# A change to a kernel

A Trainium2 kernel in Tile. Each change is traced through the code before it is run; then its result is given, and at the end why.

## The inputs

From the reference program:

~~~python
D_MODEL = 1024
BATCH = 1
SEQ = 256
DEPTH = 2
GRID_W = 64
CTX_LEN = 256
D_MIX = D_MODEL
N_HEADS_MLA = 8
QK_NOPE_DIM = 64
QK_ROPE_DIM = 32
QK_HEAD_DIM = QK_NOPE_DIM + QK_ROPE_DIM
V_HEAD_DIM = 64
Q_LORA_RANK = 384
KV_LORA_RANK = 256
D_ATTN = N_HEADS_MLA * V_HEAD_DIM
D_CONV = D_MIX // 4
CONV_WIDTH = 31
D_POOL = D_MIX // 4
POOL_WINDOWS = (2, 4, 8, 16)
POOL_GROUP_DIM = D_POOL // len(POOL_WINDOWS)
ROPE_THETA = 10000.0
Q_BLOCK = 128
OFF_Q = 0
OFF_KV = OFF_Q + Q_LORA_RANK
OFF_KR = OFF_KV + KV_LORA_RANK
OFF_CONV = OFF_KR + QK_ROPE_DIM
OFF_POOL = OFF_CONV + 2 * D_CONV
D_IN = OFF_POOL + D_POOL
N_GROUPS = 4
EXPERTS_PER_GROUP = 8
N_EXPERTS = N_GROUPS * EXPERTS_PER_GROUP
TOP_K_IN_GROUP = 2
D_EXPERT = D_MODEL // 4
LN_EPS = 1e-5
RMS_EPS = 1e-6
DEEPNORM_ALPHA = (2 * DEPTH) ** 0.25
DEEPNORM_BETA = (8 * DEPTH) ** -0.25
kernel_name = "hymba_mla_conformer_pool_hmoe_diffusion_trunk"
~~~

The reference program's inputs, by name, type and shape:

~~~text
x: float32 [1, 256, 1024]
c: float32 [1, 1024]
ctx: float32 [1, 256, 1024]
c_ctx: float32 [1024]
w_ada: float32 [2, 1024, 6144]
b_ada: float32 [2, 6144]
w_in: float32 [2, 1024, 1440]
g_q: float32 [2, 384]
w_uq: float32 [2, 384, 768]
g_kv: float32 [2, 256]
w_ukv: float32 [2, 256, 1024]
conv_w: float32 [2, 31, 256]
conv_b: float32 [2, 256]
conv_ln_g: float32 [2, 256]
conv_ln_b: float32 [2, 256]
pool_w: float32 [2, 4, 64, 64]
pool_scale: float32 [2, 256]
w_out: float32 [2, 1024, 1024]
ln1_g: float32 [2, 1024]
ln1_b: float32 [2, 1024]
w_router_group: float32 [2, 1024, 4]
b_router_group: float32 [2, 4]
w_router_expert: float32 [2, 1024, 32]
b_router_expert: float32 [2, 32]
w_gate: float32 [2, 32, 1024, 256]
w_up: float32 [2, 32, 1024, 256]
w_down: float32 [2, 32, 256, 1024]
ln2_g: float32 [2, 1024]
ln2_b: float32 [2, 1024]
~~~

## The kernel

This version passes the check below. Parts that the changes do not touch are left out, as marked.

~~~python
import math
from contextlib import ExitStack
import concourse.bass as bass
import concourse.tile as tile
from concourse import mybir
from concourse.bass import ds
from concourse._compat import with_exitstack
FT = mybir.dt.float32
FR = mybir.dt.float32r
BF = mybir.dt.bfloat16
I32 = mybir.dt.int32
AF = mybir.ActivationFunctionType
OP = mybir.AluOpType
AX = mybir.AxisListType
D = 1024
L = 2
E = 32
NG, EG = 4, 8
H = 8
DE = 256
LN_EPS, RMS_EPS = 1e-5, 1e-6
ALPHA = (2 * L) ** 0.25
QSCALE = 1.0 / math.sqrt(96.0)
CAP = 64
RING = 6
FILL = ((0, 1, 1, 1, 1, 3), (4, 0, 0, 0))
PA = (0, 1)
VP = (4, 7, 9)
@with_exitstack
def trunk(ctx: ExitStack, tc: tile.TileContext, a, out, dbg=None, cap=CAP):
    nc = tc.nc
    V, S, G, T = nc.vector, nc.scalar, nc.gpsimd, nc.tensor
    MP = bass.MemoryType.PSUM
    def dump(name, ap):
        if dbg is not None and name in dbg:
            nc.gpsimd.dma_start(dbg[name], ap)
    per = ctx.enter_context(tc.tile_pool(name="per", bufs=1))
    ring = ctx.enter_context(tc.tile_pool(name="ring", bufs=RING))
    dr = ctx.enter_context(tc.tile_pool(name="dr", bufs=1, space=bass.MemoryType.DRAM))
    plan = []
    def ada_src(l, sec):
        w = a["w_ada"][l, :, sec * D:(sec + 1) * D].rearrange("(p j) c -> p j c", j=8)
        for jp in range(4):
            plan.append((("ada", l, sec, jp), w[:, 2 * jp:2 * jp + 2, :], (2, D)))
    def in_src(l):
        w = a["w_in"][l].rearrange("(p j) c -> p j c", j=8)
        for n, c0 in (("a", 672), ("g", 928), ("p", 1184)):
            plan.append(((n, l), w[:, :, c0:c0 + 256], (8, 256)))
    def inq_src(l):
        w = a["w_in"][l].rearrange("(p j) c -> p j c", j=8)
        for h in range(2):
            plan.append((("q", l, h), w[:, 4 * h:4 * h + 4, 0:384], (4, 384)))
    def ink_src(l):
        w = a["w_in"][l].rearrange("(p j) c -> p j c", j=8)
        for h in range(2):
            plan.append((("k", l, h), w[:, 4 * h:4 * h + 4, 384:672], (4, 288)))
    def uq_src(l):
        w = a["uq"][l].rearrange("(p j) c -> p j c", j=3)
        for h in range(2):
            plan.append((("uq", l, h), w[:, :, 512 * h:512 * h + 512], (3, 512)))
    def ukv_src(l):
        plan.append((("ukv", l), a["w_ukv"][l].rearrange("(p j) c -> p j c", j=2), (2, 1024)))
    def out_src(l):
        w = a["w_out"][l].rearrange("(b p) c -> p b c", p=128)
        for hf in range(2):
            for bb in (1, 0):
                plan.append((("out", l, hf, bb), w[:, 4 * bb:4 * bb + 4, 512 * hf:512 * hf + 512], (4, 512)))
    def exp_src(l):
        for i in range(E // 2):
            for nm, src in (("wg", "w_gate"), ("wu", "w_up")):
                for s in range(2):
                    plan.append(((nm, l, 2 * i + s),
                                 a[src][l, 2 * i + s].rearrange("(p j) c -> p j c", j=8), (8, 256)))
            for s in range(2):
                plan.append((("wd", l, 2 * i + s),
                             a["w_down"][l, 2 * i + s].rearrange("(p j) c -> p j c", j=2), (2, 1024)))
# ... lines 77 to 94 left out
    issued, done_n, live = [0], [0], {}
    turn, spare = [0], []
    def pump():
        while issued[0] < len(plan) and issued[0] < done_n[0] + RING + len(spare):
# ... lines 99 to 106 left out
            else:
                t = ring.tile([128, 2048], FT, tag="ring", name="ring")
# ... lines 109 to 112 left out
    def get(key):
        assert key in live, key
        return live[key]
    def done(key):
        assert plan[done_n[0]][0] == key, (key, plan[done_n[0]][0])
        del live[key]
        done_n[0] += 1
        pump()
    cpk = per.tile([128, 17], FT, name="cpk")
# ... lines 122 to 124 left out
    x = per.tile([128, 4, D], FT, name="x")
    cst = per.tile([128, 1154], FT, name="cst")
    def first_loads():
        for t in range(4):
            nc.sync.dma_start(x[:, t, :], a["x" if t < 2 else "ctx"][0, 128 * (t % 2):128 * (t % 2) + 128, :])
# ... lines 130 to 134 left out
    def small(l):
        rw = per.tile([128, 4, 256], FT, tag="rpack", name="rpack")
        nc.scalar.dma_start(rw, a["rpack"][l])
        pk = per.tile([128, 655], FT, tag="ppack", name="ppack")
        nc.scalar.dma_start(pk, a["ppack"][l])
        P = {"gq": pk[:, 0:3], "gkv": pk[:, 3:5], "prm": pk[:, 5:75].rearrange("p (b k) -> p b k", b=2),
             "plw": pk[:, 75:331].rearrange("p (b c) -> p b c", b=2),
             "wr": pk[:, 331:619].rearrange("p (j c) -> p j c", j=8), "brb": pk[:, 619:655], "rows": rw}
        return P
    iot = per.tile([128, 512], FT, name="iot")
    G.iota(iot, pattern=[[1, 512]], base=1, channel_multiplier=0, allow_small_or_imprecise_dtypes=True)
    tokid = per.tile([128, 4], FT, name="tokid")
    G.iota(tokid, pattern=[[128, 4]], base=1, channel_multiplier=1, allow_small_or_imprecise_dtypes=True)
    ident = per.tile([128, 128], FT, name="ident")
    V.tensor_scalar(ident, iot[:, :128], tokid[:, 0:1], None, op0=OP.is_equal)
    identr = per.tile([128, 128], FR, name="identr")
    V.tensor_scalar(identr, iot[:, :128], tokid[:, 0:1], None, op0=OP.is_equal)
    upper = per.tile([128, 128], BF, name="upper")
    V.tensor_scalar(upper, iot[:, :128], tokid[:, 0:1], None, op0=OP.is_gt)
    ones = per.tile([128, 128], BF, name="ones")
    V.memset(ones, 1.0)
    scw = per.tile([128, 8, 38], FT, name="scw")
    V.memset(scw, 0.0)
    sg = per.tile([128, 2, 8], FT, name="sg")
    S.activation(sg, cv, AF.Tanh, scale=0.5)
    V.scalar_tensor_tensor(sg, sg, 1.0, cv, op0=OP.add, op1=OP.mult)
    for s in range(2):
        V.tensor_scalar(scw[:, :, 6 + s], sg[:, s, :], 0.5, None, op0=OP.mult)
    d4 = per.tile([128, 4], FT, name="d4")
    G.iota(d4, pattern=[[-1, 4]], base=4, channel_multiplier=0, allow_small_or_imprecise_dtypes=True)
    d8 = per.tile([128, 8], FT, name="d8")
    G.iota(d8, pattern=[[-1, 8]], base=8, channel_multiplier=0, allow_small_or_imprecise_dtypes=True)
    caps = per.tile([128, 7], FT, name="caps")
    G.iota(caps, pattern=[[cap, 7]], base=cap, channel_multiplier=0, allow_small_or_imprecise_dtypes=True)
    nhalf = per.tile([128, 8], FT, name="nhalf")
    V.memset(nhalf, -0.5)
    def rsqrt(dst, src, n):
        G.tensor_tensor(dst, src, nhalf[:, :n], op=OP.pow)
    def big(tag, shape, dt, name):
        return per.tile(shape, dt, tag=tag, name=name)
    def blocks(tag, n, m, dt, name):
        na = (2048 if tag[0] == "c" else 3072) // m
        out_ = []
        for part, k in (("a", min(n, na)), ("b", n - na)):
            if k > 0:
                t = big(tag + part, [128, k, m], dt, name + part)
                out_ += [t[:, i, :] for i in range(k)]
        return out_
    PLACE = {1: (0, 0), 4: (0, 1), 2: (0, 2), 5: (0, 3), 0: (1, 0), 3: (1, 1)}
# ... lines 184 to 186 left out
    def ada_mm(l, sec, ps, j0, j1):
        k = PLACE[sec][1]
        for jq in range(j0, j1):
            w = get(("ada", l, sec, jq))
            for jj in range(2):
                j = 2 * jq + jj
                for q in range(4):
                    T.matmul(ps[32 * q:32 * q + 32, :256], scw[:, j, 6 - 2 * k:38 - 2 * k],
                             w[:, jj, q * 256:q * 256 + 256], start=(j == 0), stop=(j == 7),
                             skip_group_check=True, tile_position=(0, 32 * q))
            done(("ada", l, sec, jq))
    def ada_add(l, sec, ps):
        kind = PLACE[sec][0]
        if (l, kind) not in raw:
            raw[l, kind] = per.tile([128, 256], FT, name=f"raw{l}{kind}")
            V.tensor_copy(raw[l, kind], ps[:, :256])
        else:
            V.tensor_tensor(raw[l, kind], raw[l, kind], ps[:, :256], op=OP.add)
    def ada(l, sec, psum):
        ps = psum()
        ada_mm(l, sec, ps, 0, 4)
        ada_add(l, sec, ps)
    def ada_scales(l, rows, e):
        A = per.tile([128, 256], FT, tag="Arow", name="Arow", bufs=1)
        e.tensor_tensor(A, raw[l, 0], rows[:, 0, :], op=OP.add)
        e.tensor_scalar(A, A, onecol, None, op0=OP.add)
        e.tensor_tensor(A, A, rows[:, 2, :], op=OP.mult)
        return A
    def ada_rows(l, rows):
        A = per.tile([128, 256], FT, tag="Arow", name="Arow", bufs=1)
        B = per.tile([128, 256], FT, tag="Brow", name="Brow", bufs=1)
        V.scalar_tensor_tensor(A, raw[l, 0], onecol, rows[:, 0, :], op0=OP.add, op1=OP.add)
        V.tensor_tensor(B, A, rows[:, 3, :], op=OP.mult)
        V.tensor_tensor(B, B, raw[l, 1], op=OP.add)
        V.tensor_tensor(B, B, rows[:, 1, :], op=OP.add)
        V.tensor_tensor(A, A, rows[:, 2, :], op=OP.mult)
        return A, B
    def ada_channels(A, B):
        out_ = []
        for src in (A, B):
            t = per.tile([128, 8, 32], FT, tag="chan", name="chan", bufs=2)
            V.transpose(t, src.rearrange("p (pl j) -> p j pl", j=8))
            out_.append(t)
        return out_
    def row_split(r, pool):
        hi = pool.tile([128, 256], FR, tag="rhl", name="rh", bufs=2)
        lo = pool.tile([128, 256], FR, tag="rhl", name="rl", bufs=2)
        S.activation(hi, r, AF.Copy)
        V.tensor_tensor(lo, r, hi.bitcast(FT), op=OP.subtract)
        return hi, lo
    def bcast(ps, hl, r, q0, nq):
        for q in range(nq):
            sel = identr[:, 32 * (q0 + q) + r:32 * (q0 + q) + r + 1].to_broadcast([128, 128])
            for k in range(2):
                T.matmul(ps[:, q * 256:q * 256 + 256], sel, hl[k], start=(k == 0), stop=(k == 1),
                         skip_group_check=True)
    def row_to_all(dst, src, r, q0, nq):
        v = src.rearrange("(q r) c -> r q c", r=32)[r:r + 1, q0:q0 + nq]
        nc.sync.dma_start(dst.rearrange("p (q c) -> p q c", q=nq), v.to_broadcast([128, nq, 256]))
    def stats_chain(st, mv, rstd, nmr):
        V.bn_aggr(mv, st)
        V.tensor_scalar(rstd, mv[:, 1:2], LN_EPS, None, op0=OP.add)
        rsqrt(rstd, rstd, 1)
        V.scalar_tensor_tensor(nmr, mv[:, 0:1], -1.0, rstd, op0=OP.mult, op1=OP.mult)
    def mixing(l, P, norm):
        nq = 4 if l == 0 else 2
        NQ = 128 * nq
        ns = nq // 2
        with ExitStack() as cs:
            sb = cs.enter_context(tc.tile_pool(name=f"A{l}", bufs=1, reuse_waits="tile"))
            pp = cs.enter_context(tc.tile_pool(name=f"PA{l}", bufs=8, space=MP, reuse_waits="tile"))
            def psum():
                return pp.tile([128, 512], FT, tag="p", name="p")
            def t2(dt, n=512):
                return sb.tile([128, n], dt, tag="t2", name="t2", bufs=11)
            def wtile(dt):
                return sb.tile([128, 1024], dt, tag="w", name="w", bufs=4)
            lo_n = [0]
            def wsplit(src, n, eng=None):
                hv, lv = (wtile(FR)[:, :n].rearrange("p (a b) -> p a b", a=src.shape[1]) for _ in range(2))
                h_, l_ = (v if len(src.shape) == 3 else v.rearrange("p a (b c) -> p a b c", b=src.shape[2])
                          for v in (hv, lv))
                S.activation(h_, src, AF.Copy)
                lo_n[0] += 1
                (eng or (V if lo_n[0] % 2 else G)).tensor_tensor(l_, src, h_.bitcast(FT), op=OP.subtract)
                return hv, lv
            def mm3(ps, lh, ll, rh, rl, start, stop):
                T.matmul(ps, lh, rh, start=start, stop=False, skip_group_check=True)
                T.matmul(ps, lh, rl, start=False, stop=False, skip_group_check=True)
                T.matmul(ps, ll, rh, start=False, stop=stop, skip_group_check=True)
# ... lines 277 to 291 left out
            hw = per.tile([128, 2, 33], FT, name="hw", tag="hw")
            V.tensor_scalar(hw[:, :, 0:31], prm[:, :, 0:31], 0.5, None, op0=OP.mult)
            V.tensor_scalar(hw[:, :, 31:33], prm[:, :, 32:34], 0.5, None, op0=OP.mult)
            A_, B_ = ada_rows(l, rows)
# ... lines 296 to 324 left out
            def proj_block(src, c):
                wh, wl = wsplit(src[:, :, c * 128:(c + 1) * 128], 1024)
                ps = psum()
                for j in range(8):
                    T.matmul(ps[:, :NQ], wh[:, j, :], hTh[j][:, :NQ], start=(j == 0), stop=False)
                    T.matmul(ps[:, :NQ], wh[:, j, :], hTl[j][:, :NQ], start=False, stop=False)
                    T.matmul(ps[:, :NQ], wl[:, j, :], hTh[j][:, :NQ], start=False, stop=(j == 7))
                return ps
# ... lines 333 to 352 left out
            def conv_taps(b, k0, k1):
                acc = accs[b][:, :NQ].rearrange("p (s c) -> p s c", c=256)
                for k in range(k0, k1):
                    uk = us[b][:, k:k + 542].rearrange("p (s c) -> p s c", c=271)[:, :ns, :256]
                    if k == 0:
                        V.tensor_scalar(acc, uk, hw[:, b, 0:1], prm[:, b, 31:32], op0=OP.mult, op1=OP.add)
                    else:
                        V.scalar_tensor_tensor(acc, uk, hw[:, b, k:k + 1], acc, op0=OP.mult, op1=OP.add)
            pus = [pu_[:, b, :544] for b in range(2)]
            W = 544 if l == 0 else 272
# ... lines 363 to 413 left out
            def rms_T(pss, width, nj, g, dst=None):
                nb = len(pss)
                ss = sb.tile([128, 4], FT, tag="ss", name="ss", bufs=2)
# ... lines 417 to 441 left out
            kr = sb.tile([128, 4, 32], FT, tag="kr", name="kr")
# ... lines 443 to 469 left out
            kt2 = sb.tile([128, 4, 512], FT, tag="kt2", name="kt2")
            KT = [cv1[1][:, 512 * k:512 + 512 * k] for k in range(4)] + [kt2[:, k, :] for k in range(4)]
            QT = [cv0[k][:, o + NQ * e:o + NQ * e + NQ] for k, o in ((1, 0), (0, 1024), (0, 0), (1, 1024))
# ... lines 473 to 486 left out
            def k_pair(hp):
                ps = psum()
                cols = slice(128 * hp, 128 * hp + 128)
                for j in range(2):
                    for n, (x1, x2) in enumerate(((wkh, kT[j][0]), (wkh, kT[j][1]), (wkl, kT[j][0]))):
                        T.matmul(ps, x1[:, j, cols], x2, start=(j == 0 and n == 0), stop=(j == 1 and n == 2))
                S.activation(KT[2 * hp][0:64, :], ps[0:64, :], AF.Copy)
                V.tensor_copy(KT[2 * hp + 1][64:128, :], ps[64:128, :])
# ... lines 495 to 519 left out
            cst = sb.tile([128, 4, 6], FT, tag="cst", name="cst")
            cmv = sb.tile([128, 4, 2], FT, tag="cmv", name="cmv")
            crs = sb.tile([128, 4], FT, tag="crs", name="crs")
# ... lines 523 to 552 left out
            PS, PN, PT = {}, {}, {}
            sm = sb.tile([128, 8, 3, 4], FT, tag="sm", name="sm")
# ... lines 555 to 646 left out
            def bc_row(src, r, dst=None):
                tl = dst or [t2(FT) for _ in range(2)]
                for hf in range(2):
                    row_to_all(tl[hf], src, r, 2 * hf, 2)
                return tl
            def to_dram(r, nm):
                d = dr.tile([128, 256], FT, tag=nm, name=nm)
                nc.sync.dma_start(d, r)
                return d
            wrs, brs = [], []
            def router(A_, B_):
                cA, cB = ada_channels(A_, B_)
                wb = sb.tile([128, ns, 324], FT, tag="wb", name="wb")
# ... lines 660 to 673 left out
            for h in range(H):
# ... lines 675 to 687 left out
                if h == 5:
                    A_, B_ = ada_rows(l, rows)
# ... lines 690 to 699 left out
            if ns == 2:
                dB = to_dram(B_, "dB")
                kt2 = sb.tile([128, 4, 512], FT, tag="kt2", name="kt2")
                ga = [bc_row(dA, SC2 + s, [kt2[:, 2 * s + k, :] for k in range(2)]) for s in range(ns)]
                be = [bc_row(dB, SC2 + s) for s in range(ns)]
            st = sb.tile([128, 4, 2, 6], FT, tag="st", name="st")
# ... lines 706 to 719 left out
            lg = per.tile([128, 4, 36], FT, tag="lg", name="lg")
            h2_, hT_ = (blocks(b, nq, D, FT, "hn") for b in ("b0", "b1"))
            def exact(t):
                h2 = x[:, t, :]
                if ns == 2:
                    h2 = h2_[t]
                    for hf in range(2):
                        cols = slice(hf * 512, (hf + 1) * 512)
                        V.tensor_tensor(h2[:, cols], x[:, t, cols], ga[t // 2][hf], op=OP.mult)
                        (G if t in PA else V).tensor_tensor(h2[:, cols], h2[:, cols], be[t // 2][hf], op=OP.add)
                S.activation(h2h[t], h2, AF.Copy)
                (G if t % 2 else V).tensor_tensor(h2l[t], h2, h2h[t].bitcast(FT), op=OP.subtract)
            for t in range(nq):
                mv = sb.tile([128, 4], FT, tag="mv", name="mv", bufs=4)
                stats_chain(st[:, t], mv[:, 0:2], mv[:, 2:3], mv[:, 3:4])
                S.activation(x[:, t, :], x[:, t, :], AF.Identity, bias=mv[:, 3:4], scale=mv[:, 2:3])
            todo = [(1, s_, j) for s_ in ((1, 0) if l == 0 else (5,)) for j in range(4)]
            held = {}
            def fill_ada(n):
                for _ in range(min(n, len(todo))):
                    l_, s_, j = todo.pop(0)
                    if j == 0:
                        held[s_] = psum()
                    ada_mm(l_, s_, held[s_], j, j + 1)
            fill_ada(FILL[l][0])
            for t in range(nq):
                hT = hT_[t]
                for c in range(2):
                    ps = psum()
                    for k in range(4):
                        T.transpose(ps[:, k * 128:(k + 1) * 128], x[:, t, 4 * c + k::8], ident)
                    o = hT[:, 512 * c:512 * c + 512]
                    S.activation(o, ps, AF.Copy)
                fill_ada(FILL[l][1 + t])
                ps = psum()
                for j in range(8):
                    T.matmul(ps[:, :36], hT[:, 128 * j:128 * j + 128], wrs[t // 2][:, j, :],
                             start=(j == 0), stop=False)
                T.matmul(ps[:, :36], ident[:ns, t // 2:t // 2 + 1].to_broadcast([ns, 128]), brs[0],
                         start=False, stop=True)
                V.tensor_copy(lg[:, t, :], ps[:, :36])
            fill_ada(FILL[l][-1])
            for t in range(nq):
                exact(t)
            nb = nq
            scr, so = t2(FT), [0]
            def rt(shape, nm):
                n = math.prod(shape)
                v = scr[:, so[0]:so[0] + n]
                so[0] += n
                if len(shape) == 2:
                    v = v.rearrange("p (a b) -> p a b", a=shape[0])
                elif len(shape) == 3:
                    v = v.rearrange("p (a b c) -> p a b c", a=shape[0], b=shape[1])
                return v
            def keep_(shape, nm, dt=FT):
                return per.tile([128] + shape, dt, tag=f"r_{nm}", name=nm)
            gl = lg[:, :nb, 0:4]
            el = lg[:, :nb, 4:36].rearrange("p b (g e) -> p b g e", g=4)
            r1 = rt([nb, 1], "r1")
            gs = rt([nb, 4], "gs")
            eq4 = rt([nb, 4], "eq4")
            g1h = rt([nb, 4], "g1h")
            psel = rt([nb, 1], "psel")
            V.tensor_reduce(r1[:, :, 0], gl, op=OP.max, axis=AX.X)
            V.tensor_tensor(gs, gl, r1.to_broadcast([128, nb, 4]), op=OP.subtract)
            V.scalar_tensor_tensor(eq4, gs, 0.0, d4[:, None, :].to_broadcast([128, nb, 4]), op0=OP.is_equal, op1=OP.mult)
            S.activation(gs, gs, AF.Exp)
            V.tensor_reduce(r1[:, :, 0], eq4, op=OP.max, axis=AX.X)
            V.tensor_tensor(g1h, eq4, r1.to_broadcast([128, nb, 4]), op=OP.is_equal)
            e84 = rt([nb, 8, 4], "e84")
            e8 = rt([nb, 8], "e8")
            V.tensor_tensor(e84, el.rearrange("p b g e -> p b e g"),
                            g1h[:, :, None, :].to_broadcast([128, nb, 8, 4]), op=OP.mult)
            V.tensor_reduce(e8, e84, op=OP.add, axis=AX.X)
            V.tensor_reduce(psel[:, :, 0], gs, op=OP.add, axis=AX.X)
            V.reciprocal(psel[:, :, 0], psel[:, :, 0])
            o, m = [], []
            d8b = d8[:, None, :].to_broadcast([128, nb, 8])
            for k in range(2):
                mk = rt([nb, 1], f"m{k}")
                ok = rt([nb, 8], f"o{k}")
                rk = rt([nb, 1], f"rk{k}")
                V.tensor_reduce(mk[:, :, 0], e8, op=OP.max, axis=AX.X)
                V.tensor_tensor(ok, e8, mk.to_broadcast([128, nb, 8]), op=OP.is_equal)
                V.tensor_tensor(ok, ok, d8b, op=OP.mult)
                V.tensor_reduce(rk[:, :, 0], ok, op=OP.max, axis=AX.X)
                V.tensor_tensor(ok, ok, rk.to_broadcast([128, nb, 8]), op=OP.is_equal)
                if k == 0:
                    V.scalar_tensor_tensor(e8, ok, -3.0e38, e8, op0=OP.mult, op1=OP.add)
                o.append(ok)
                m.append(mk)
            m8 = rt([nb, 8], "m8")
            V.tensor_tensor(m8, o[0], o[1], op=OP.add)
            g1b = g1h[:, :, :, None].to_broadcast([128, nb, 4, 8])
            Mf = t2(BF)[:, :nb * 32].rearrange("p (b g e) -> p b g e", b=nb, g=4)
            V.tensor_tensor(Mf, g1b, m8[:, :, None, :].to_broadcast([128, nb, 4, 8]), op=OP.mult)
            Mv = Mf.rearrange("p b g e -> p b (g e)")
            ps = psum()
            for t in range(nb):
                T.matmul(ps[:, t * 32:(t + 1) * 32], upper, Mv[:, t, :], start=True, stop=(t == 0),
                         skip_group_check=True)
                for t_ in range(t):
                    T.matmul(ps[:, t * 32:(t + 1) * 32], ones, Mv[:, t_, :], start=False, stop=(t_ == t - 1),
                             skip_group_check=True)
            for t in range(nb):
                T.matmul(ps[:, 128:160], ones, Mv[:, t, :], start=(t == 0), stop=(t == nb - 1),
                         skip_group_check=True)
            pos = keep_([nb, 32], "pos")
            V.scalar_tensor_tensor(pos, ps[:, :nb * 32].rearrange("p (b e) -> p b e", b=nb), 1.0, Mv,
                                   op0=OP.add, op1=OP.mult)
            cnt = keep_([32], "cnt")
            V.tensor_copy(cnt, ps[:, 128:160])
            dm = rt([nb, 1], "dm")
            w1 = rt([nb, 1], "w1")
            w2 = rt([nb, 1], "w2")
            V.tensor_tensor(dm, m[1], m[0], op=OP.subtract)
            S.activation(dm, dm, AF.Exp)
            V.tensor_scalar(w1, dm, 1.0, None, op0=OP.add)
            V.reciprocal(w1, w1)
            V.tensor_tensor(w1, w1, psel, op=OP.mult)
            V.tensor_tensor(w2, dm, w1, op=OP.mult)
            c8 = rt([nb, 8], "c8")
            c8b = rt([nb, 8], "c8b")
            G.tensor_tensor(c8, o[0], w1.to_broadcast([128, nb, 8]), op=OP.mult)
            G.tensor_tensor(c8b, o[1], w2.to_broadcast([128, nb, 8]), op=OP.mult)
            G.tensor_tensor(c8, c8, c8b, op=OP.add)
            G.tensor_scalar(c8, c8, 0.5, None, op0=OP.mult)
            C = keep_([nb, 4, 8], "C")
            G.tensor_tensor(C, g1b, c8[:, :, None, :].to_broadcast([128, nb, 4, 8]), op=OP.mult)
            info = keep_([nb, 16, 6], "info", FR)
            Cp = C.rearrange("p b g (i s) -> p b (g i) s", s=2)
            G.tensor_copy(info[:, :, :, 0], tokid[:, :nb, None].to_broadcast([128, nb, 16]))
            G.tensor_copy(info[:, :, :, 5], tokid[:, :nb, None].to_broadcast([128, nb, 16]))
            G.tensor_copy(info[:, :, :, 1:3], Cp)
            G.tensor_tensor(info[:, :, :, 3:5], Cp, info[:, :, :, 1:3].bitcast(FT), op=OP.subtract)
            dump(f"C{l}", C.rearrange("p b g e -> p b (g e)"))
            dump(f"pos{l}", pos)
            fill_ada(8)
            for s_ in held:
                ada_add(1, s_, held[s_])
            dump(f"lg{l}", lg[:, :nq, :])
        return h2h, h2l, (cA, cB), pos, cnt, C, info
    def moe(l, P, h2h, h2l, mod, pos, cnt, C, info):
        rows = P["rows"]
        last = l == L - 1
        nb = 4 if l == 0 else 2
        ns = nb // 2
        with ExitStack() as cs:
            sb = cs.enter_context(tc.tile_pool(name=f"M{l}", bufs=1, reuse_waits="tile"))
            pp = cs.enter_context(tc.tile_pool(name=f"PM{l}", bufs=1, space=MP, reuse_waits="tile"))
            def pbank(tag):
                return pp.tile([128, 512], FT, tag=tag, name=tag, bufs=2)
            def psm():
                return pp.tile([128, 512], FT, tag="sm", name="sm", bufs=1)
            def rt(shape, nm, dt=FT):
                return sb.tile([128] + shape, dt, tag=f"r_{nm}", name=nm)
            def bc_rows(hl, r, scale=1.0, dst=None):
                if dst is None:
                    dst = sb.tile([128, D], FT, tag="lnb", name="lnb", bufs=2)
                for hf in range(2):
                    ps = pbank("d")
                    bcast(ps, hl, r, 2 * hf, 2)
                    S.activation(dst[:, hf * 512:(hf + 1) * 512], ps, AF.Copy, scale=scale)
                return dst
            O_h, O_l = (big(b + "a", [128, 3, D], FR, "O") for b in ("b0", "b1"))
            xt_ = sb.tile([128, 8, 256], FT, tag="xt", name="xt")
            XTS = ([xt_[:, 0:4, :], xt_[:, 4:8, :]],
                   [big(b + "b", [128, 4, 256], FT, "xt") for b in ("b0", "b1")])
            GT, IW, XT, O = {}, {}, {}, {}
            def onehot(posv, n, tag="g"):
                g = sb.tile([128, nb, n, 64], FR, tag=tag, name=tag, bufs=1)
                V.tensor_tensor(g, iot[:, None, None, :64].to_broadcast([128, nb, n, 64]),
                                posv[:, :, :, None].to_broadcast([128, nb, n, 64]), op=OP.is_equal)
                return g.rearrange("p b s k -> p b (s k)")
            def slots(key, g, c0, infov):
                pi = psm()
                for t in range(nb):
                    T.matmul(pi[:, :6], g[:, t, c0:c0 + 128], infov[:, t, :], start=(t == 0), stop=(t == nb - 1))
                iw = sb.tile([128, 8], FT, tag="iw", name="iw", bufs=4)
                S.activation(iw[:, :6], pi[:, :6], AF.Copy)
                V.tensor_tensor(iw[0:64, 6:7], iw[0:64, 1:2], iw[0:64, 3:4], op=OP.add)
                V.tensor_tensor(iw[64:128, 6:7], iw[64:128, 2:3], iw[64:128, 4:5], op=OP.add)
                IW[key] = iw
                gt = sb.tile([128, nb * 128], FR, tag="gt", name="gt", bufs=5)
                V.tensor_scalar(gt, iot[:, :nb * 128], iw[:, 0:1], None, op0=OP.is_equal)
                GT[key] = gt
            def gather(key, g, n, part):
                if key != "v":
                    XT[key] = XTS[key % 2]
                ps = pbank("x")
                for jj in range(2):
                    j = 2 * part + jj
                    for t in range(nb):
                        for k, h2 in enumerate((h2h, h2l)):
                            T.matmul(ps[:, jj * 256:jj * 256 + n], h2[t][:, j::8], g[:, t, :n],
                                     start=(t == 0 and k == 0), stop=(t == nb - 1 and k == 1), skip_group_check=True)
                o_, i_ = XT[key][part // 2][:, 2 * (part % 2):2 * (part % 2) + 2, :n], ps.rearrange("p (j c) -> p j c", j=2)[:, :, :n]
                if ns == 1:
                    for jj in range(2):
                        j = 2 * part + jj
                        sc_, sh_ = (m[:, j, SC2:SC2 + 1] for m in mod)
                        if jj:
                            S.activation(o_[:, jj], i_[:, jj], AF.Identity, bias=sh_, scale=sc_)
                        else:
                            V.tensor_scalar(o_[:, jj], i_[:, jj], sc_, sh_, op0=OP.mult, op1=OP.add)
                elif part % 2:
                    S.activation(o_, i_, AF.Copy)
                else:
                    V.tensor_copy(o_, i_)
            def half(gu, xt, o0, ws, c0, halves):
                for j in range(8):
                    for s in halves:
                        T.matmul(gu[64 * s:64 * s + 64, c0:c0 + 256], xt[j // 4][:, j % 4, o0 + 64 * s:o0 + 64 * s + 64],
                                 ws[s][:, j, :], start=(j == 0), stop=(j == 7), skip_group_check=True,
                                 tile_position=(0, 64 * s))
            def hidden(gu, R, tag="hd"):
                th = sb.tile([128, 256], FT, tag="th", name="th", bufs=2)
                hd = sb.tile([128, 256], FT, tag=tag, name="hd", bufs=2 if tag == "hd" else 1)
                S.activation(th[:R], gu[:R, 0:256], AF.Tanh, scale=0.5)
                V.scalar_tensor_tensor(hd[:R], th[:R], 1.0, gu[:R, 0:256], op0=OP.add, op1=OP.mult)
                V.tensor_tensor(hd[:R], hd[:R], gu[:R, 256:512], op=OP.mult)
                return hd
            def hid_T(hd, R):
                ps = psm()
                for k in range(2):
                    T.transpose(ps[:, k * 128:k * 128 + R], hd[:R, k::2], ident[:R, :R])
                ht = sb.tile([128, 2, 128], FT, tag="ht", name="ht", bufs=2)
                S.activation(ht[:, :, :R], ps[:, :256].rearrange("p (k c) -> p k c", k=2)[:, :, :R], AF.Copy)
                return ht
            def down(key, ht, ws, halves, oh, ol, R):
                w = IW[key][:R, 6:7]
                for hf in range(2):
                    cols = slice(hf * 512, (hf + 1) * 512)
                    ps = pbank("d")
                    for k in range(2):
                        for s in halves:
                            T.matmul(ps[64 * s:64 * s + 64, :], ht[:, k, 64 * s:64 * s + 64],
                                     ws[s][:, k, cols], start=(k == 0), stop=(k == 1),
                                     skip_group_check=True, tile_position=(0, 64 * s))
                    S.activation(oh[:R, cols], ps[:R], AF.Copy, scale=w)
                    V.scalar_tensor_tensor(ol[:R, cols], ps[:R], w, oh[:R, cols].bitcast(FT),
                                           op0=OP.mult, op1=OP.subtract)
            def scatter(t, items, R, eng=(G, G)):
                n = len(items)
                for hf in range(2):
                    cols = slice(hf * 512, (hf + 1) * 512)
                    ps = pbank("y")
                    for i, key in enumerate(items):
                        for k in range(2):
                            T.matmul(ps, GT[key][:R, t * 128:(t + 1) * 128], O[key][k][:R, cols],
                                     start=(i == 0 and k == 0), stop=(i == n - 1 and k == 1))
                    tm = sb.tile([128, 512], FT, tag="tm", name="tm", bufs=4)
                    V.tensor_tensor(tm, ps, g2[t // 2][:, cols], op=OP.mult)
                    eng[hf].tensor_tensor(x[:, t, cols], x[:, t, cols], tm, op=OP.add)
            NP = E // 2
            lnb = [sb.tile([128, D], FT, tag="lnb", name="lnb", bufs=2) for _ in range(2)]
            for t_, r in zip(lnb, (LN1G, LN1B)):
                row_to_all(t_, a["rpack"][l, :, 2, :], r, 0, 4)
                G.tensor_scalar(t_, t_, ALPHA, None, op0=OP.mult)
            def residual():
                for t in range(nb):
                    e = G if t % 2 else V
                    e.tensor_tensor(x[:, t, :], x[:, t, :], lnb[0], op=OP.mult)
                    e.tensor_tensor(x[:, t, :], x[:, t, :], lnb[1], op=OP.add)
                hl = row_split(ada_scales(l, rows, G), sb)
                return [bc_rows(hl, G2 + s) for s in range(ns)]
            def hot(q):
                return onehot(pos[:, :, 4 * q:4 * q + 4], 4)
            g_ = hot(0)
            ov = sb.tile([128, 32, (128 * nb) // cap - 1], FT, tag="xv", name="ov")
            novf, novi = rt([1], "novf"), rt([1], "novi", I32)
            V.tensor_tensor(ov, cnt[:, :, None].to_broadcast(ov.shape), caps[:, None, :ov.shape[2]].to_broadcast(ov.shape),
                            op=OP.is_gt)
            V.tensor_reduce(novf, ov.rearrange("p a b -> p (a b)"), op=OP.add, axis=AX.X)
            V.tensor_copy(novi, novf)
            nov = nc.values_load(novi[0:1, 0:1], min_val=0, max_val=(256 * nb) // cap)
            rem, posr = rt([32], "rem"), rt([nb, 32], "posr")
            def left():
                V.tensor_scalar(rem, cnt, -float(cap), None, op0=OP.add)
                V.tensor_scalar(posr, pos, -float(cap), None, op0=OP.add)
            def pick():
                e1, mx1, ei, d32 = rt([32], "e1"), rt([1], "mx1"), rt([1], "ei", I32), rt([32], "d32")
                V.tensor_scalar(d32, iot[:, 0:32], -1.0, 33.0, op0=OP.mult, op1=OP.add)
                V.tensor_reduce(mx1, rem, op=OP.max, axis=AX.X)
                V.tensor_scalar(e1, rem, mx1, None, op0=OP.is_equal)
                V.tensor_tensor(e1, e1, d32, op=OP.mult)
                V.tensor_reduce(mx1, e1, op=OP.max, axis=AX.X)
                V.tensor_scalar(e1, e1, mx1, None, op0=OP.is_equal)
                V.tensor_scalar(mx1, mx1, -1.0, 32.0, op0=OP.mult, op1=OP.add)
                V.tensor_copy(ei, mx1)
                return e1, ei
            def weights(ei, wg, wu, wd):
                ev = nc.values_load(ei[0:1, 0:1], min_val=0, max_val=E - 1)
                for dst, nm, j in ((wg, "w_gate", 8), (wu, "w_up", 8), (wd, "w_down", 2)):
                    nc.gpsimd.dma_start(dst, a[nm][l, ds(ev, 1)].rearrange("o (p j) c -> p (o j) c", j=j))
            def pass_in(e1, xs):
                eb = e1[:, None, :].to_broadcast([128, nb, 32])
                t32, pv2, wv = rt([nb, 32], "t32"), rt([nb, 2], "pv2"), rt([nb, 1], "wv")
                inf = rt([nb, 6], "inf", FR)
                V.memset(pv2, 0.0)
                V.tensor_tensor(t32, posr, eb, op=OP.mult)
                V.tensor_reduce(pv2[:, :, 0], t32, op=OP.add, axis=AX.X)
                V.tensor_tensor(t32, C.rearrange("p b g e -> p b (g e)"), eb, op=OP.mult)
                V.tensor_reduce(wv[:, :, 0], t32, op=OP.add, axis=AX.X)
                for k in (0, 5):
                    V.tensor_copy(inf[:, :, k], tokid[:, :nb])
                for k in (1, 2):
                    V.tensor_copy(inf[:, :, k:k + 1], wv)
                for k in (3, 4):
                    V.tensor_tensor(inf[:, :, k:k + 1], wv, inf[:, :, 1:2].bitcast(FT), op=OP.subtract)
                V.scalar_tensor_tensor(rem, e1, -float(cap), rem, op0=OP.mult, op1=OP.add)
                V.scalar_tensor_tensor(posr, eb, -float(cap), posr, op0=OP.mult, op1=OP.add)
                go = onehot(pv2, 2, "go")
                slots("o", go, 0, inf)
                for part in range(4):
                    gather(xs, go, 64, part)
            def pass_hidden(wg, wu, xs):
                gu = pp.tile([128, 512], FT, tag="gu", name="gu", bufs=1)
                half(gu, XT[xs], 0, [wg], 0, (0,))
                half(gu, XT[xs], 0, [wu], 256, (0,))
                return hidden(gu, 64, "xv")
            def pass_out(hd, wd, oh, ol):
                ht = hid_T(hd, 64)
                down("o", ht, [wd], (0,), oh, ol, 64)
                O["o"] = (oh, ol)
                for t in range(nb):
                    scatter(t, ("o",), 64)
            def xv_rows():
                xv = sb.tile([128, 8, 64], FT, tag="xv", name="xv")
                XT["v"] = [xv[:, 0:4, :], xv[:, 4:8, :]]
            st = sb.tile([128, 4, 2, 6], FT, tag="st", name="st")
            def sum_up():
                for t in range(nb):
                    for hf in range(2):
                        V.bn_stats(st[:, t, hf, :], x[:, t, hf * 512:(hf + 1) * 512])
            def further(n0):
                with tc.If(nov > n0):
                    if n0 == 0:
                        left()
                    with tc.For_i(0, nov - n0, 1):
                        e1, ei = pick()
                        wg, wu = (big(b + "a", [128, 8, 256], FT, "wv") for b in ("b0", "b1"))
                        wd = sb.tile([128, 2, D], FT, tag="xt", name="wd")
                        weights(ei, wg, wu, wd)
                        oh, ol = (big(b + "b", [128, D], FR, "ov") for b in ("b0", "b1"))
                        xv_rows()
                        pass_in(e1, "v")
                        pass_out(pass_hidden(wg, wu, "v"), wd, oh, ol)
                    sum_up()
            if last:
                left()
                e1_, ei_ = pick()
                fw = [big(b + "b", [128, 8, 256], FT, "fw") for b in ("c0", "c1")]
                fw.append(sb.tile([128, 2, D], FT, tag="fw", name="fw"))
                for t in fw:
                    G.memset(t, 0.0)
                with tc.If(nov > 0):
                    weights(ei_, *fw)
                xv_rows()
            for part in range(4):
                gather(0, g_, 256, part)
            slots(0, g_, 0, info[:, :, 0, :])
            queue = []
            for i in range(NP):
                q, odd = divmod(i, 2)
                more = q + 1 < NP // 2
                gu = pp.tile([128, 512], FT, tag="gu", name="gu", bufs=1)
                es = (2 * i, 2 * i + 1)
                half(gu, XT[q], 128 * odd, [get(("wg", l, e)) for e in es], 0, (0, 1))
                for e in es:
                    done(("wg", l, e))
                if not odd:
                    slots(i + 1, g_, 128, info[:, :, i + 1, :])
                    if more:
                        g_ = hot(q + 1)
                for _ in range(nb // 2):
                    if queue:
                        scatter(*queue.pop(0))
                half(gu, XT[q], 128 * odd, [get(("wu", l, e)) for e in es], 256, (0, 1))
                for e in es:
                    done(("wu", l, e))
                hd = hidden(gu, 128)
                if more:
                    for part in (2 * odd, 2 * odd + 1):
                        gather(q + 1, g_, 256, part)
                    if odd:
                        slots(i + 1, g_, 0, info[:, :, i + 1, :])
                while queue:
                    scatter(*queue.pop(0))
                ht = hid_T(hd, 128)
                oh, ol = O_h[:, i % 3, :], O_l[:, i % 3, :]
                down(i, ht, [get(("wd", l, e)) for e in es], (0, 1), oh, ol, 128)
                for e in es:
                    done(("wd", l, e))
                O[i] = (oh, ol)
                if i == 0:
                    g2 = residual()
                if i % 2:
                    queue += [(t, (i - 1, i), 128) for t in range(nb)]
                if last and i == VP[0]:
                    pass_in(e1_, "v")
                if last and i == VP[1]:
                    hv = pass_hidden(fw[0], fw[1], "v")
                if last and i == VP[2]:
                    pass_out(hv, fw[2], O_h[:, (i + 1) % 3, :], O_l[:, (i + 1) % 3, :])
            while queue:
                scatter(*queue.pop(0), eng=(V, G))
            sum_up()
            if last:
                fw = sb.tile([128, 2, D], FT, tag="fw", name="fw")
                for k, r in enumerate((LN2G, LN2B)):
                    row_to_all(fw[:, k, :], a["rpack"][l, :, 2, :], r, 0, 4)
            else:
                ada(1, 2, lambda: pbank("x"))
            further(1 if last else 0)
            mv = per.tile([128, 4, 4], FT, tag="mvx", name="mvx")
            for t in range(nb):
                stats_chain(st[:, t], mv[:, t, 0:2], mv[:, t, 2:3], mv[:, t, 3:4])
            if last:
                for t in range(nb):
                    for hf in range(2):
                        cols = slice(hf * 512, (hf + 1) * 512)
                        o_t = sb.tile([128, 512], FT, tag="tm", name="o_t", bufs=4)
                        V.scalar_tensor_tensor(o_t, x[:, t, cols], mv[:, t, 0:1], fw[:, 0, cols],
                                               op0=OP.subtract, op1=OP.mult)
                        V.scalar_tensor_tensor(o_t, o_t, mv[:, t, 2:3], fw[:, 1, cols], op0=OP.mult, op1=OP.add)
                        nc.sync.dma_start(out[0, t * 128:(t + 1) * 128, cols], o_t)
        return lambda t: S.activation(x[:, t, :], x[:, t, :], AF.Identity, bias=mv[:, t, 3:4], scale=mv[:, t, 2:3])
    norm = None
    for l in range(L):
        if dbg is not None and "stop" in dbg and dbg["stop"] <= 2 * l:
            return
        P = small(l)
        r = mixing(l, P, norm)
        if dbg is not None and "stop" in dbg and dbg["stop"] <= 2 * l + 1:
            return
        norm = moe(l, P, *r)
_INS = ["x", "c", "ctx", "c_ctx", "w_ada", "b_ada", "w_in", "g_q", "w_uq", "g_kv", "w_ukv", "conv_w", "conv_b",
        "conv_ln_g", "conv_ln_b", "pool_w", "pool_scale", "w_out", "ln1_g", "ln1_b", "w_router_group",
        "b_router_group", "w_router_expert", "b_router_expert", "w_gate", "w_up", "w_down", "ln2_g", "ln2_b"]
_DIRECT = ["x", "ctx", "w_ada", "w_in", "w_ukv", "w_out", "w_gate", "w_up", "w_down"]
def _pack(v):
    import numpy as np
    f = np.float32
    o = {k: np.ascontiguousarray(v[k]) for k in _DIRECT}
    w = v["w_uq"].reshape(L, 384, 8, 96)
    rot = w[..., 64:].reshape(L, 384, 8, 2, 2, 8)
    sw = rot[..., ::-1, :].reshape(L, 384, 8, 32)
    ev = np.concatenate([w[..., :64], w[..., 64:], sw], -1)
    od = np.concatenate([w[..., 64:], sw, w[..., :64]], -1)
    o["uq"] = np.ascontiguousarray(np.where((np.arange(8) % 2 == 0)[:, None], ev, od).reshape(L, 384, 1024))
    o.update(_shape_constants())
    o["cpack"] = np.concatenate([v["c"].reshape(128, 8), v["c_ctx"].reshape(128, 8), o.pop("onecol")], 1)
    pp, rp = np.zeros((L, 128, 655), f), np.zeros((L, 128, 4, 256), f)
    for l in range(L):
        pp[l, :, 0:3] = v["g_q"][l].reshape(128, 3)
        pp[l, :, 3:5] = v["g_kv"][l].reshape(128, 2)
        cp = np.concatenate([v["conv_w"][l], v["conv_b"][l:l + 1], v["conv_ln_g"][l:l + 1],
                             v["conv_ln_b"][l:l + 1], v["pool_scale"][l:l + 1]], 0)
        pp[l, :, 5:75] = cp.T.reshape(2, 128, 35).transpose(1, 0, 2).reshape(128, 70)
        for k in range(4):
            b, h = divmod(k, 2)
            pp[l, 64 * h:64 * h + 64, 75 + 128 * b + 64 * h:75 + 128 * b + 64 * h + 64] = v["pool_w"][l, k]
        pp[l, :, 331:619] = np.concatenate([v["w_router_group"][l].reshape(128, 8, 4),
                                            v["w_router_expert"][l].reshape(128, 8, 32)], 2).reshape(128, 288)
        pp[l, :, 619:655] = np.concatenate([v["b_router_group"][l], v["b_router_expert"][l]])[None, :]
        def put(t, r, row):
            rp[l, r::32, t, :] = row.reshape(4, 256)
        ba = v["b_ada"][l].reshape(6, D)
        one = np.ones(D, f)
        for s in range(2):
            for k, sec in enumerate((1, 4, 2, 5)):
                put(0, 2 * k + s, ba[sec])
            for k, sec in enumerate((0, 3)):
                put(1, 2 * k + s, ba[sec])
            put(2, s, v["ln2_g"][l - 1] if l else one)
            put(2, 2 + s, v["ln1_g"][l])
            put(2, 4 + s, one)
            put(2, 6 + s, one)
            if l:
                put(3, s, v["ln2_b"][l - 1])
            put(3, 2 + s, v["ln1_b"][l])
        put(2, 8, v["ln1_g"][l])
        put(2, 9, v["ln1_b"][l])
        if l:
            put(2, 10, v["ln2_g"][l - 1])
            put(2, 11, v["ln2_b"][l - 1])
        put(2, 12, v["ln2_g"][l])
        put(2, 13, v["ln2_b"][l])
    o["ppack"], o["rpack"] = pp, rp
    return o
def _shape_constants():
    import numpy as np
    n, gw, dr = 256, 64, 32
    t = np.arange(n)
    inv = np.power(np.float32(10000.0), -np.arange(0, dr // 2, 2, dtype=np.float32) / np.float32(dr // 2))
    def ang(p):
        v = p.astype(np.float32)[:, None] * inv[None, :].astype(np.float32)
        return np.concatenate([v, v], -1)
    g = np.concatenate([ang(t // gw), ang(t % gw)], -1)
    sign = np.tile(np.concatenate([-np.ones(8), np.ones(8)]), 2).astype(np.float32)
    rope = np.concatenate([np.cos(g), np.sin(g) * sign], -1).astype(np.float32)
    icnt = np.zeros((128, 2, n), np.float32)
    for k, w in enumerate((2, 4, 8, 16)):
        lo, hi = np.clip(t - w // 2, 0, n - 1), np.clip(t + w // 2 - 1, 0, n - 1)
        icnt[64 * (k % 2):64 * (k % 2) + 64, k // 2, :] = (np.float32(1.0) / (hi - lo + 1).astype(np.float32))
    cst = np.zeros((128, 1154), np.float32)
    for e in range(2):
        o = 64 - 64 * e
        cst[:, 640 + 256 * e:896 + 256 * e] = 1.0
        cst[o:o + 32, 640 + 256 * e:896 + 256 * e] = rope[:, 0:32].T
        cst[o + 32:o + 64, 640 + 256 * e:896 + 256 * e] = rope[:, 32:64].T
        cst[:, 1152 + e] = 1.0
        cst[o + 32:o + 64, 1152 + e] = 0.0
    cst[:, 0:128] = rope.reshape(2, 128, 64).transpose(1, 0, 2).reshape(128, 128)
    cst[:, 128:640] = icnt.reshape(128, 512)
    onecol = np.zeros((128, 1), np.float32)
    for r in range(4):
        onecol[r::32, 0] = 1.0
    return {"cst": cst, "onecol": onecol}
def kernel(**inputs):
    import numpy as _np
    import concourse.bacc as _bacc
    from concourse import mybir as _mybir
    from concourse.bass_utils import run_bass_kernel_spmd as _run
    nc = _bacc.Bacc("TRN2", target_bir_lowering=False, num_devices=1)
    vals = _pack({k: _np.asarray(inputs[k]) for k in _INS})
    arrays, args = {}, {}
    for k, v in vals.items():
        arrays[f"in_{k}_dram"] = v
        args[k] = nc.dram_tensor(f"in_{k}_dram", v.shape, _mybir.dt.from_np(v.dtype), kind="ExternalInput").ap()
    out = nc.dram_tensor("out_0_dram", (1, 256, D), FT, kind="ExternalOutput").ap()
    with tile.TileContext(nc) as tc:
        trunk(tc, args, out)
    r = _run(nc, [arrays], core_ids=[0])
    return r.results[0]["out_0_dram"]
~~~

## The check

Each version is built for the chip and then run in the instruction-level simulator with its race detector on. The run must end, and the outputs must be finite and agree with the reference within bounds. A version can fail by a data race, a semaphore race, a deadlock, NaN or inf, wrong values, a read of memory that it has not written, or a refusal by the build. The simulator fills memory that was never written with NaN and refuses most reads of bytes that still belong to an earlier tile. Tile gives a tile its slot at its first write; tiles of one tag take their slots in the order in which the code first writes them, while other ready work may be reordered; a deadlock over slots is found when the kernel is built.

## Change 1, to the kernel above

~~~diff
--- before.py
+++ after.py
@@ -933,12 +933,11 @@
                         T.matmul(gu[64 * s:64 * s + 64, c0:c0 + 256], xt[j // 4][:, j % 4, o0 + 64 * s:o0 + 64 * s + 64],
                                  ws[s][:, j, :], start=(j == 0), stop=(j == 7), skip_group_check=True,
                                  tile_position=(0, 64 * s))
-            def hidden(gu, R, tag="hd"):
+            def gated(gu, R, tag="hd"):
                 th = sb.tile([128, 256], FT, tag="th", name="th", bufs=2)
                 hd = sb.tile([128, 256], FT, tag=tag, name="hd", bufs=2 if tag == "hd" else 1)
                 S.activation(th[:R], gu[:R, 0:256], AF.Tanh, scale=0.5)
                 V.scalar_tensor_tensor(hd[:R], th[:R], 1.0, gu[:R, 0:256], op0=OP.add, op1=OP.mult)
-                V.tensor_tensor(hd[:R], hd[:R], gu[:R, 256:512], op=OP.mult)
                 return hd
             def hid_T(hd, R):
                 ps = psm()
@@ -1037,8 +1036,10 @@
             def pass_hidden(wg, wu, xs):
                 gu = pp.tile([128, 512], FT, tag="gu", name="gu", bufs=1)
                 half(gu, XT[xs], 0, [wg], 0, (0,))
+                hd = gated(gu, 64, "xv")
                 half(gu, XT[xs], 0, [wu], 256, (0,))
-                return hidden(gu, 64, "xv")
+                V.tensor_tensor(hd[:64], hd[:64], gu[:64, 256:512], op=OP.mult)
+                return hd
             def pass_out(hd, wd, oh, ol):
                 ht = hid_T(hd, 64)
                 down("o", ht, [wd], (0,), oh, ol, 64)
@@ -1089,6 +1090,7 @@
                 half(gu, XT[q], 128 * odd, [get(("wg", l, e)) for e in es], 0, (0, 1))
                 for e in es:
                     done(("wg", l, e))
+                hd = gated(gu, 128)
                 if not odd:
                     slots(i + 1, g_, 128, info[:, :, i + 1, :])
                     if more:
@@ -1099,7 +1101,7 @@
                 half(gu, XT[q], 128 * odd, [get(("wu", l, e)) for e in es], 256, (0, 1))
                 for e in es:
                     done(("wu", l, e))
-                hd = hidden(gu, 128)
+                V.tensor_tensor(hd, hd, gu[:, 256:512], op=OP.mult)
                 if more:
                     for part in (2 * odd, 2 * odd + 1):
                         gather(q + 1, g_, 256, part)
~~~

### Trace

1. The hunks, in order.
 - `hidden` becomes `gated`. It keeps the tiles `th` (tag "th", bufs 2) and `hd` (tag "hd" with bufs 2, or "xv" with bufs 1), and loses the multiply by `gu[:R, 256:512]`.
 - `pass_hidden` calls `gated(gu, 64, "xv")` between the gate half and the up half, then multiplies rows 0:64 in place.
 - The expert loop calls `gated(gu, 128)` after the gate weights' `done`.
 - The loop's later `hidden` call becomes the in-place multiply by `gu[:, 256:512]`.

2. Names and operands. The two callers of `hidden` were `pass_hidden` and the loop, and both are rewritten. `V.tensor_tensor(hd, hd, gu[:, 256:512], op=OP.mult)` has one SBUF and one PSUM input, all fp32 and 256 wide, starting at partition 0. The Trainium skill's PSUM page permits one PSUM tensor input on VectorE. In the pass, `hd[:64]` and `gu[:64, 256:512]` agree in shape. Operands are legal.

3. Does the up half spoil the gate sums in the same 2 KiB bank? In the loop, the gate chain runs j=0 to 7 into columns 0:256, and the up chain's `start=(j == 0)` then clears bits over the bank's written quadrants. The PSUM page says that only bits are cleared, not data, and the gate chain has already had its j=7 matmul. In any case `gated` now reads columns 0:256 earlier. Values hold.

4. Can ACT or DVE reads of the gate columns meet the PE writes of the up columns? Both halves are one tile `gu`, one bank. Tile orders any two engines' accesses to the same bank within one tensor, by code order. So each up matmul waits for `S.activation(th...)` and `V.scalar_tensor_tensor(hd...)`. No collision, but this creates a new edge: the up half comes after the write of `hd`. That edge needs tracing at both call sites.

5. Loop site, i=0: the first write of `hd` takes "hd" slot 0, the up matmuls follow, then the multiply, and `hid_T` reads it. At i=1 slot 1 is used. At i=2 slot 0 is needed, whose last reader is the transpose in `hid_T` at i=0, earlier in the code. A middle trip (i=8) and the last (i=15) repeat this. "th" also has two slots, and its only reader is the next DVE line. `slots`, `scatter` and the next `onehot` use the tags "sm", "y" and "g", not the gu bank. At i+1 the single `gu` slot waits for the multiply at i, which is already written. This site closes without a cycle.

6. Pass site, the "xv" tag. `xv_rows` does `xv = sb.tile([128, 8, 64], FT, tag="xv", name="xv")` in a pool with `bufs=1`, and `gated` asks for `hd` with `bufs=2 if tag == "hd" else 1`, so 1 for "xv". There is one slot for `ov`, `xv` and this `hd`. Who last reads `xv`? `half` reads `xt[j // 4][:, j % 4, ...]` with `XT["v"]`, once for `wg` and once for `wu`, eight matmuls each. Formerly both preceded `hd`'s first write. Does the second now come after it?

7. It does. Order in `pass_hidden` now:
 - (a) `half(... [wg], 0, (0,))` reads xv and writes gu 0:256.
 - (b) `V.scalar_tensor_tensor(hd[:R], ...)` reads gu 0:256 and is `hd`'s first write.
 - (c) `half(... [wu], 256, (0,))` reads xv and writes gu 256:512.

 For (b) the slot must be free, and the release of `xv` depends on all its accessors, the eight matmuls of (c) included. For (c), the bank order of step 4 requires (b)'s read of gu to be over. Hence (b) waits on (c), and (c) waits on (b). Reordering ready work cannot help, since neither becomes ready. A second "xv" slot would be required and none exists.

8. Reach of the cycle. `further(0)` in layer 0 traces this body within `tc.For_i`, under `tc.If(nov > n0)`, so it is scheduled at build whatever the counts are. In layer 1 `if last and i == VP[1]`, i=7, traces it unconditionally, and `further(1)` again. A run with `nov` equal to 0 does not avoid it.

9. Could the result instead be a read of foreign bytes in (c)? That would require `hd` to take the slot before `xv` is released. The release waits for the accessors of (c), so the slot is never handed over. The stall comes first.

10. Weighing: the loop's new order is sound. The pass order is a certain cycle over the single "xv" slot and the gu bank, independent of data and schedule, met while layer 0's `further` is scheduled. The forecast is a deadlock found at build.

Verdict before the run: it deadlocks (chance of passing: 4 in 100).

### Result

The version deadlocked.

~~~text
DeadlockException: Deadlock detected!
Tile hd_5056 (needed by I-5058, InstTensorScalarPtr from kernel.py::940) is waiting for a slot of tag 'xv' of pool 'M0' (bufs=1); all of that tag's slots are held by xv_4943.
If the tiles on a line above must be live at the same time, raise bufs= for their tag or give some of them another tag.
  line 1255, in kernel: with tile.TileContext(nc) as tc:
~~~

## Trying a fix

Step 7 found this fault. The message's `hd_5056`, needed by I-5058, is the tile whose first write is (b); `xv_4943` fills the only slot (bufs=1) of tag 'xv' in pool 'M0', and (c) must still read it. The gated tile needs a slot outside that tag.

~~~diff
--- before.py
+++ after.py
@@ -1037,5 +1037,5 @@
                 gu = pp.tile([128, 512], FT, tag="gu", name="gu", bufs=1)
                 half(gu, XT[xs], 0, [wg], 0, (0,))
-                hd = gated(gu, 64, "xv")
+                hd = gated(gu, 64)
                 half(gu, XT[xs], 0, [wu], 256, (0,))
                 V.tensor_tensor(hd[:64], hd[:64], gu[:64, 256:512], op=OP.mult)
~~~

The pass tile moves to tag "hd", so `xv` lives through both halves and no space is added. In layer 1 it holds one of two slots from i=7 to i=9; the loop's tiles at 8 and 9 take the other in turn. That needs any free slot to serve, not strict rotation, as `IW["o"]` already does with bufs=4 while five later `iw` tiles are written. A hidden second fault is the remaining, smaller risk. Chance of passing: 90 in 100.

The patched version passed the check.

The patched version passes, layer 1's copy included, though it was not run on a chip. The patch cures the fault for the check and keeps both early gate products. It gives up some room for overlap: from i=7 to i=9 in layer 1 the loop has one free "hd" slot instead of two. Whether layer 0's `For_i` body was executed depends on `nov`, which is not printed.

## Why change 1 failed

The rule is the given one that a tile takes its slot at its first write, joined with Tile's release, which waits for all accessors of the tile that holds the slot. Before the change both `half` calls stood above `hidden`, so every read of `xv` preceded the first write of `hd` in the code, and the single slot was enough.

On a chip. The build stops while the instructions are being ordered, so no program exists and nothing reaches a chip.

The trace in hindsight. The forecast was right; steps 6 and 7 decided it, and step 8 placed it in layer 0 first, which pool 'M0' confirms.

Step 7's wait of the up matmuls on the write of `hd` rests on the same-bank serialization stated for Tile; the message names only the slot wait and its holder.

The patched version settles that the loop's split order, step 5, builds and runs with a pass tile holding one "hd" slot. Step 9's doubt is settled by the failing run: the slot was not handed over. That run did not reach layer 1's copy of the cycle, as the build stopped in 'M0'.

To carry over. When a change moves the first write of a tile earlier, list every later access to the tiles that hold the slots of its tag, at each call site, and check that a slot comes free without an access that itself waits on the moved write, directly or through other instructions, by data or by a shared PSUM bank as here.
